# A change to a kernel

A Trainium2 kernel in raw Bass. Each change is traced through the code before it is run; then its result is given, and at the end why.

## The inputs

From the reference program:

~~~python
D_MODEL = 1024
BATCH = 1
SEQ = 1024
DEPTH = 1
GRID_W = 64
CTX_LEN = 256
HEAD_DIM = 64
A_HEADS = 8
A_KV_HEADS = 2
A_WINDOW = 128
A_BLOCK = 128
B_HEADS = 8
NA_MAX_KH = 8
NA_KW = 16
NA_ROW_BLOCK = 2
A_WIDTH = A_HEADS * HEAD_DIM
A_KV_WIDTH = A_KV_HEADS * HEAD_DIM
B_WIDTH = B_HEADS * HEAD_DIM
MIX_WIDTH = A_WIDTH + B_WIDTH
IN_COLS = A_WIDTH + 2 * A_KV_WIDTH + 3 * B_WIDTH
FFN_HIDDEN = -(-8 * D_MODEL // (3 * 256)) * 256
N_MOD = 6
ROPE_BASE = 10000.0
EPS = 1e-6
CHUNK = 64
N_MIXERS = 4
GLA_HEADS = 4
GLA_DK = (D_MODEL // 2) // GLA_HEADS
GLA_DV = D_MODEL // GLA_HEADS
GLA_GATE_RANK = 16
GLA_TAU = 16.0
GLA_IN = 2 * GLA_HEADS * GLA_DK + 2 * GLA_HEADS * GLA_DV + GLA_GATE_RANK
POOL_WINDOWS = (2, 4, 8, 16)
POOL_GROUPS = len(POOL_WINDOWS)
POOL_GW = D_MODEL // POOL_GROUPS
SSD_DINNER = 2 * D_MODEL
SSD_HEADDIM = 64
SSD_HEADS = SSD_DINNER // SSD_HEADDIM
SSD_GROUPS = 4
SSD_HPG = SSD_HEADS // SSD_GROUPS
SSD_STATE = 128
SSD_CONV = 4
SB_HEADS = 16
def setup_inputs(seed=0):
    out = dict(first_inputs(seed))
    for name, value in second_inputs(seed + 1).items():
        if name != "x":
            out[name + "_2"] = value
    return out
def setup_inputs(seed=0):
    import zlib
    import numpy as np
    out = dict(_drawn_inputs(seed))
    spreads = {}
    factors = {'norm1_g': 3.813,
     'qn_a': 8.0,
     'kn_a': 8.0,
     'sink_a': 8.0,
     'qn_b': 8.0,
     'kn_b': 8.0,
     'rpb_b': 8.0,
     'on_a': 3.027,
     'on_b': 3.03,
     'ffn_norm_w_2': 4.519,
     'final_norm_w_2': 2.851,
     'gla_norm_w_2': 5.305,
     'ffn_conv_b_2': 4.504}
    for name, (base, spread) in spreads.items():
        noise = np.random.default_rng([zlib.crc32(name.encode()), seed]).standard_normal(out[name].shape)
        drawn = base * np.exp(spread * noise) if base else spread * noise
        out[name] = __import__('jax').numpy.asarray(drawn.astype(out[name].dtype))
    for name, factor in factors.items():
        out[name] = (out[name] * factor).astype(out[name].dtype)
    return out
~~~

## The kernel

This version passes the check below. Parts that the changes do not touch are left out, as marked.

~~~python
from contextlib import ExitStack
import numpy as np
import concourse.bass as bass
from concourse import mybir
F = mybir.dt.float32
R = mybir.dt.float32r
BF = mybir.dt.bfloat16
ALU = mybir.AluOpType
ACT = mybir.ActivationFunctionType
AX = mybir.AxisListType.X
KB = 1024
BIG = 1.0e30
C_ID, C_ONE, C_BLK, C_PERM, C_SUF, C_DV, C_ML, C_MR = [128 * i for i in range(8)]
C_IND = 1024
C_EPS = 1026
C_N = 1032
# ... lines 17 to 22 left out
NPAIR, NSLAB, NHID = 22, 44, 22
# ... lines 24 to 30 left out
DNG = [4, 2, 4, 4, 4, 4]
# ... lines 32 to 51 left out
        self.sem, self.at, self.n = sem, {}, 0
    def mark(self, event):
        self.n += 1
        assert self.at.setdefault(event, self.n) == self.n, event
        return self.sem, 1
    def __call__(self, event):
        return self.sem, self.at[event]
class Landing:
    def __init__(self, sems, per=1):
        self.sems, self.per = sems, per
    def inc(self, n):
        return self.sems[n % len(self.sems)], 16
# ... lines 64 to 67 left out
        self.n, self.i, self.of, self.back, self.held = n, 0, {}, [[] for _ in range(n)], None
# ... lines 69 to 75 left out
        self.of[name], self.back[j] = j, list(back)
# ... lines 77 to 90 left out
def slab_of(kind, m=0):
    return PLAN.index((kind, m))
def slab_src(T, s):
    kind, m = PLAN[s]
# ... lines 95 to 101 left out
UNITS = [("k", 0, True)] + [("k", m, False) for m in range(4)] + [("q", m, True) for m in range(4)]
UNITS += [("v", m, False) for m in range(5)] + [("q", m, False) for m in range(4)]
NU = len(UNITS)
ROPED, VALUES = 8, 13
TURNS = [_u for _u in range(NU) if UNITS[_u][2]]
# ... lines 107 to 133 left out
def build(nc, T, out):
    o = 16512
    def at(name, off, shape, dt):
        return nc.alloc_sbuf_tensor_at(name, shape, dt, offset=off)
    cst = at("cst", o, [128, C_N], F); o += C_N * 4
# ... lines 139 to 153 left out
    A_RAW, A_W = o, o + 12 * KB
# ... lines 155 to 157 left out
    AH = o
# ... lines 159 to 162 left out
    wb_at = [A_W, A_W + 4 * KB, A_W + 8 * KB, A_W + 12 * KB, V + 44 * KB, V + 48 * KB]
# ... lines 164 to 178 left out
    ID = cst[:, C_ID:C_ID + 128]
    EPS = cst[:, C_EPS:C_EPS + 1]
    ONE = cst[:, C_ONE:C_ONE + 128]
    P_QB, P_KA, P_KB, P_V = U, U + 16 * KB, U + 21 * KB, U + 41 * KB
    P_QA, P_CS = U + 66 * KB, U + 82 * KB
    P_SQ, P_RS, P_RP = U + 90 * KB, U + 95 * KB, U + 100 * KB
# ... lines 185 to 194 left out
    qa = at("qa", P_QA, [128, 4, 1024], F)
    cs = at("cs", P_CS, [128, 2, 1024], F)
    sq = at("sq", P_SQ, [128, 1280], F)
    rs = at("rs", P_RS, [128, 1280], F)
# ... lines 199 to 204 stand in the diff
    pt = at("pt", AH + 11 * KB, [128, 2, 2, 7, 128], R)
    qs = [at(f"qs{z}", a, [128, 1024], R) for z, a in enumerate([A_W, AH + 25 * KB])]
    qx = at("qx", A_W + 8 * KB, [128, 1024], R)
    kh = [at(f"kh{z}", a, [128, 1280], R) for z, a in enumerate([A_RAW, AH + 29 * KB])]
    kl = [at(f"kl{z}", a, [128, 1280], R) for z, a in enumerate([A_RAW + 5 * KB, AH + 41 * KB])]
    osq = at("osq", AH + 62 * KB, [128, 512], F)
    ii = at("ii", AH + 39 * KB, [128, 64], F)
# ... lines 212 to 249 left out
    with ExitStack() as ctx:
        S = [ctx.enter_context(nc.psum_tensor(f"S{i}", [128, 1024], F)) for i in range(3)]
# ... lines 252 to 261 left out
        l_x, l_raw, l_mod, l_mr, l_bias = (landing("l_" + n, k) for n, k in
                                           (("x", 8), ("raw", 3), ("mod", 4), ("mr", 3), ("bias", 2)))
# ... lines 264 to 268 left out
        made, summed, turned = signal("made"), signal("summed"), signal("turned")
        mod_made, l_turn = signal("mod_made"), landing("l_turn", 1, 8)
        scored, weighed, joined, swung = signal("scored"), signal("weighed"), signal("joined"), signal("swung")
        gated, held_g, kv_made, o_made = signal("gated"), signal("held_g"), signal("kv_made"), signal("o_made")
        a_set, a_sq, a_ln, a_rs, a_aff = (signal("a_" + n) for n in ("set", "sq", "ln", "rs", "aff"))
# ... lines 274 to 278 left out
        d_nrm, d_rp, d_set, d_ot, d_nm, d_pl = (signal("d_" + n) for n in ("nrm", "rp", "set", "ot", "nm", "pl"))
# ... lines 280 to 286 left out
        SL, ML, BANK = Slots(3), Slots(2), {}
# ... lines 288 to 325 left out
        def row_free(f, s):
            if f == "f2":
                return a_ub(("f2", s))
            return a_act(("f1", s)) if s < 2 else d_mul(("f1", 1, s - 2))
# ... lines 330 to 336 stand in the diff
                return (qa if rope else qb)[:, m, :], 1024
            return (ka[:, :] if rope else kb[:, m, :]), 1280
        def tensor_program(e):
            def step(w, name, kt, mm, k, j, hi, lo, jc=None, cx=None, each=None, parts=(0, 1, 2)):
                for n in parts:
# ... lines 342 to 344 left out
                    first, last = k == 0 and n == 0, k == kt - 1 and n == 2
                    lhs = wt[:, w % 2, k, 0:mm]
                    e.matmul(S[j][0:mm, 0:512], lhs, x[:, k, 0:512], start=first, stop=last)
                    i = e.matmul(S[j][0:mm, 512:1024], lhs, x[:, k, 512:1024], start=first, stop=last)
                    if cx is not None:
                        i = e.matmul(M[jc][0:mm, 0:256], lhs, cx[n // 2][:, k, :], start=first, stop=last)
# ... lines 351 to 380 left out
            def gemm_pair(names, ws, ready, ready_lo, backs, backs_c=(None, None), cx=None, mms=(128, 128), fill=(), both=4, warm=0):
# ... lines 382 to 390 left out
                def run_hi(a, k):
                    e.wait_ge(*ready(k))
                    if cx is not None:
                        e.wait_ge(*a_hh(("inc", k)))
# ... lines 395 to 397 left out
                def run_lo(a, k):
                    e.wait_ge(*ready_lo(k))
                    if cx is not None:
                        e.wait_ge(*d_hl(("inc", k)))
# ... lines 402 to 422 left out
            j = SL.take(e, "ms", (a_ln, "ms"))
            jc = ML.take(e, "ms", (a_ln, "ms"))
# ... lines 425 to 434 left out
            for k in range(8):
# ... lines 436 to 439 left out
                e.matmul(M[jc][:, 0:256], ONE, xq[:, a, 1024:1280], start=k == 0, stop=k == 7).then_inc(*summed.mark(("ms", k)))
# ... lines 441 to 447 left out
            def unit_sums(u, j=None):
# ... lines 449 to 471 left out
                i.then_inc(*summed.mark(u))
# ... lines 473 to 476 left out
            for s in range(2, NU):
# ... lines 478 to 481 left out
                if s == NU - 1:
# ... lines 483 to 486 left out
            last_sum = SL.take(e, ("sum", NU - 1), (a_ln, NU - 1))
# ... lines 488 to 504 left out
            def join(i):
                s = i % 2
                e.wait_ge(*d_ot(i))
                if i == 0:
                    e.wait_ge(*d_set("ii"))
                e.matmul(S[s][:, 960:1024], ot[:, i % 2, :], ii[:, :], start=True, stop=True).then_inc(*joined.mark(i))
# ... lines 511 to 543 left out
            def turn_weights(i):
# ... lines 545 to 547 left out
                for half in range(2):
# ... lines 549 to 552 left out
                    for x in tiles:
                        i_ = e.transpose(bank[k][:, 128 * (x - 4 * half):128 * (x - 4 * half) + 128],
                                         pp[:, i % 3, 128 * x:128 * x + 128], ID)
# ... lines 556 to 566 left out
                    e.wait_ge(*p_v(n))
                for x, v in enumerate([8, 9] + [k0 // 128 + x for x in range(nt - 2)]):
                    i_ = e.matmul(M[i % 2][:, 0:256], vh[:, n % 2, v, :], pt[:, i % 2, :, x, :], start=x == 0, stop=x == nt - 1)
                i_.then_inc(*weighed.mark(i))
# ... lines 571 to 577 stand in the diff
                    if i < NI + 2:
                        e.wait_ge(*a_exp(i - 2))
                    e.wait_ge(*a_out(i - 6))
                    if i >= NI + 2:
# ... lines 582 to 604 left out
            def sum_squares(tag):
                a = 0 if tag == "out" else 1
                j = SL.take(e, tag, (a_ln, (tag, 1)))
# ... lines 608 to 610 left out
                for c, r in enumerate(HALF):
                    e.wait_ge(*a_sq((tag, 7, c)))
                    e.matmul(S[j][:, r], ONE, sqt[:, a, r], start=False, stop=True).then_inc(*summed.mark((tag, c)))
# ... lines 614 to 667 left out
            def ffn(f, dn):
# ... lines 669 to 691 left out
                def down(g, m, j, k, halves=(0, 1)):
# ... lines 693 to 699 left out
                    for n_, (wt, x) in enumerate(((hi, fh[a % 8]), (lo, fh[a % 8]), (hi, fl[a % 8]))):
                        if n_ == 2 and m == 0:
                            e.wait_ge(*p_fl((dn, a)))
                        first, last = k == 0 and n_ == 0, k == DNG[g] - 1 and n_ == 2
# ... lines 704 to 794 left out
            def head_sums(h):
                j = SL.take(e, ("hs", h), (a_ln, ("hs", h)))
                e.wait_ge(*p_gsq(h))
                e.matmul(S[j][:, 0:512], cst[:, C_DV:C_DV + 128], gsq[:, 0, 0:512], start=True, stop=True)
                e.matmul(S[j][:, 512:1024], cst[:, C_DV:C_DV + 128], gsq[:, 0, 512:1024], start=True, stop=True).then_inc(*summed.mark(("hs", h)))
# ... lines 800 to 827 left out
        def scalar_program(e):
            def split_hi(w):
# ... lines 830 to 839 left out
                e.activation(flat(wh[:, w % 2, :, :])[:, 0:n], raw[:, w % 3, 0:n], ACT.Copy).then_inc(*w_hi.mark(w))
            e.wait_ge(*l_const(0))
            e.activation(csl[:, :], csl[:, :], ACT.Silu).then_inc(*a_set.mark("csl"))
            e.activation(idb[:, :], ID, ACT.Copy)
            e.activation(mlb[:, :], cst[:, C_ML:C_ML + 128], ACT.Copy)
            e.activation(mrb[:, :], cst[:, C_MR:C_MR + 128], ACT.Copy).then_inc(*a_set.mark("masks"))
            for k in range(8):
# ... lines 847 to 850 left out
                if k >= 3:
                    e.wait_ge(*summed(("ms", k - 3)))
                e.activation(xq[:, k % 3, :], xw[:, k, :], ACT.Square).then_inc(*a_sq.mark(("ms", k)))
            j, jc = SL.of["ms"], ML.of["ms"]
            e.wait_ge(*summed(("ms", 7)))
            e.activation(rs[:, 0:1024], S[j][:, :], ACT.Ln, bias=EPS)
            e.activation(rs[:, 1024:1280], M[jc][:, 0:256], ACT.Ln, bias=EPS).then_inc(*a_ln.mark("ms"))
            e.wait_ge(*a_ln("ms"))
            e.activation(rs[:, :], rs[:, :], ACT.Exp, scale=-0.5).then_inc(*a_rs.mark("ms"))
            split_hi(0)
            split_hi(1)
            for k in range(8):
                xk = xw[:, k, :]
                e.wait_ge(*d_xr(k))
                e.activation(xk[:, 0:1024], xk[:, 0:1024], ACT.Identity, bias=mv[:, M_MOD + k:M_MOD + k + 1]).then_inc(*a_aff.mark(k))
                e.activation(xk[:, 1024:1280], xk[:, 1024:1280], ACT.Identity,
                             bias=mv[:, M_CMOD + k:M_CMOD + k + 1]).then_inc(*a_aff.mark(("c", k)))
                e.wait_ge(*a_aff(k))
                e.activation(hh[:, k, :], xk[:, 0:1024], ACT.Copy).then_inc(*a_hh.mark(("in", k)))
                e.wait_ge(*a_aff(("c", k)))
                e.activation(hch[:, k, :], xk[:, 1024:1280], ACT.Copy).then_inc(*a_hh.mark(("inc", k)))
            def unit_norm(u):
                kind, m, rope = UNITS[u]
                j = SL.of["sum", u]
                if kind == "v":
                    jc, c = ML.of["sum", u], 128 * m
                    e.wait_ge(*turned(u))
                    if m == 0:
                        e.wait_ge(*d_mr(31))
                    e.activation(vv[:, 0:8, c:c + 128], S[j][:, :].rearrange("p (a b) -> p a b", b=128), ACT.Copy)
                    e.activation(vv[:, 8:10, c:c + 128], M[jc][:, 0:256].rearrange("p (a b) -> p a b", b=128), ACT.Copy).then_inc(*a_vv.mark(u))
                    return
                dst, w = unit_tile(u)
                e.wait_ge(*d_ev(u))
                if u > 0:
                    if UNITS[u - 1][0] != "v":
                        e.wait_ge(*summed(u - 1))
# ... lines 888 to 893 stand in the diff
                if u == VALUES + 1:
                    e.wait_ge(*p_rope(ROPED))
                rs = unit_rs(u)
                i = e.activation(rs[:, 0:1024], S[j][:, :], ACT.Ln, bias=EPS)
                i.then_inc(*a_ln.mark(u))
                last = u
# ... lines 900 to 909 stand in the diff
            unit_norm(0)
            split_hi(3)
            e.wait_ge(*l_cb(0))
            e.activation(cb[:, :], cb[:, :], ACT.Silu).then_inc(*a_set.mark("cb"))
            for s in range(2, NU):
                if s == NU - 1:
                    e.wait_ge(*made(NU - 2))
                    e.wait_ge(*p_rope(ROPED))
                    e.activation(qs[0][0:64, :], qa[0:64, 0, :], ACT.Copy).then_inc(*a_k.mark(("q", 0)))
                    e.activation(kh[0][0:64, :], ka[0:64, :], ACT.Copy).then_inc(*a_k.mark(("k", 0)))
                unit_norm(s - 1)
                if s + 2 < NU:
                    split_hi(s + 2)
                if s == VALUES:
                    e.wait_ge(*a_vv(VALUES - 1))
                    e.wait_ge(*p_rope(ROPED))
                    for n in range(2):
                        e.activation(vh[:, n, :, 0:64], vv[:, :, 64 * n:64 * n + 64], ACT.Copy).then_inc(*a_k.mark(("v", n)))
            e.wait_ge(*l_sink(0))
            e.activation(snk[:, 8:16], snk[:, 0:8], ACT.Copy, scale=-1.0).then_inc(*a_set.mark("sink"))
            unit_norm(NU - 1)
            def out_square(n, b, got):
# ... lines 932 to 936 left out
                else:
                    e.wait_ge(*d_set("ii"))
                e.activation(osq[:, :], (oa, ob)[n][:, b, :], ACT.Square, accum_out=oss[:, c:c + 1]).then_inc(*a_osq.mark(("sq", c)))
            def out_ln(n):
                o8 = slice(8 * n, 8 * n + 8)
                e.wait_ge(*a_osq(("sq", 8 * n + 7)))
                e.activation(ors[:, o8], oss[:, o8], ACT.Ln, bias=EPS, scale=1.0 / 512).then_inc(*a_osq.mark(("ln", n)))
            def out_exp(n):
                o8 = slice(8 * n, 8 * n + 8)
                e.wait_ge(*a_osq(("ln", n)))
                e.activation(ors[:, o8], ors[:, o8], ACT.Exp, scale=-0.5).then_inc(*a_osq.mark(("r", n)))
            for i in range(NI + 4):
                if i < NI:
                    n, kind, h, p, b, k0, L = ITEMS[i]
                    if kind == "b" and b == 0:
                        e.wait_ge(*l_bias(h))
                        e.activation(bt[h % 2][:, :], bt[h % 2][:, :], ACT.Copy, scale=-1.0).then_inc(*a_bt.mark(h))
                if i >= 4:
                    n, kind, h, p, b, k0, L = ITEMS[i - 4]
                    if kind == "a" and b % 4 == 3:
                        c = 8 * (n % 4) + b - 3
                        e.wait_ge(*a_exp(i - 4))
                        e.activation(dsn[:, c:c + 4], nmx[:, c:c + 4], ACT.Exp, bias=snk[:, h:h + 1]).then_inc(*a_sink.mark((n, b // 4)))
                if 1 <= i <= NI:
                    k0, L = ITEMS[i - 1][5:]
                    nt = (256 + L + 127) // 128
                    for half in range(1 + LAST_HALF[i - 1]):
# ... lines 964 to 969 left out
                        e.activation(flat(pt[:, (i - 1) % 2, 0, 4 * half:4 * half + x, :]), src, ACT.Copy).then_inc(*a_pt.mark((i - 1, half)))
                if i < NI:
                    n, kind, h, p, b, k0, L = ITEMS[i]
                    c, w = b + 8 * (n % 4), 256 + L
                    e.wait_ge(*d_nm(i))
                    if i >= 3:
# ... lines 976 to 995 stand in the diff
                        out_square(1, b, (15, 0) if b == 0 else None)
                if i == NI + 2:
                    split_hi(FIRST["out"] + 1)
                    e.preload_act_table_set("natural_log")
            w0 = FIRST["out"]
            def turn_out(k):
                g = vec[:, V_ONA + k:V_ONA + k + 1]
                for half in range(2):
                    e.wait_ge(*turned(("out", k, half)))
                    e.activation(hh[:, k, HALF[half]], turned_out(k, half), ACT.Copy, scale=g).then_inc(*a_hh.mark(("out", k, half)))
# ... lines 1006 to 1019 left out
            def rstd(tag, dst):
                j = SL.of[tag]
                for c, r in enumerate(HALF):
                    e.wait_ge(*summed((tag, c)))
                    e.activation(dst[:, r], S[j][:, r], ACT.Ln, bias=EPS).then_inc(*a_ln.mark((tag, c)))
                for c, r in enumerate(HALF):
                    e.wait_ge(*a_ln((tag, c)))
                    e.activation(dst[:, r], dst[:, r], ACT.Exp, scale=-0.5).then_inc(*a_rs.mark((tag, c)))
            def normed(tag):
                rstd(tag, rs2)
                for c, r in enumerate(HALF):
                    e.wait_ge(*d_y((tag, 0, c)))
                    e.activation(hh[:, 0, r], tt_[:, TT[tag, 0], r], ACT.Copy).then_inc(*a_hh.mark((tag, 0) if c else (tag, 0, 0)))
                for k in range(1, 8):
                    e.wait_ge(*d_y((tag, k)))
                    e.activation(hh[:, k, :], tt_[:, TT[tag, k], :], ACT.Copy).then_inc(*a_hh.mark((tag, k)))
# ... lines 1036 to 1046 left out
            def block_hi(f, w0, n):
# ... lines 1048 to 1055 left out
                e.activation(flat(wbh[wslot(f, n)][:, :, :])[:, 0:x.shape[1]], x, ACT.Copy).then_inc(*w_hi.mark((f, n)))
# ... lines 1057 to 1066 left out
            def part_hi(f, part, j):
# ... lines 1068 to 1072 left out
                e.activation(th[part][:, j, :], src, ACT.Copy).then_inc(*a_th.mark((f, part, j)))
            def keep(f, t):
# ... lines 1075 to 1079 left out
                e.activation(cp1[:, q % 2, :], quarter(q, p), ACT.Copy).then_inc(*a_cp.mark((f, q)))
# ... lines 1081 to 1084 left out
            def tap(q, s):
# ... lines 1086 to 1092 left out
                e.activation(buf[:, s, :], ub[:, 2 * (q % 2) + s, 2:1026], ACT.Identity, scale=vec[:, V_CW + 88 + n:V_CW + 89 + n],
                             bias=vec[:, V_CB + n:V_CB + n + 1]).then_inc(*a_tap.mark(("f2", q, s)))
# ... lines 1095 to 1257 left out
            for m in range(4):
# ... lines 1259 to 1262 left out
                e.activation(gq[:, m, :], S[SL.of[w]][:, :], ACT.Copy, scale=float(128 ** -0.5)).then_inc(*a_q.mark(m))
            def form(k):
# ... lines 1265 to 1267 left out
                e.activation(hh[:, k, :], vo_part(k), ACT.Copy).then_inc(*a_hh.mark(("go", k)))
            for m in range(8):
# ... lines 1270 to 1278 left out
                e.activation(gt2[:, m % 2, :], S[SL.of[w]][:, :], ACT.Silu).then_inc(*a_gate.mark(m))
# ... lines 1280 to 1287 left out
        def vector_program(e):
# ... lines 1289 to 1291 left out
            last = None
            for n in range(16 - NPM):
# ... lines 1294 to 1296 left out
                for i in range(2):
                    c = (M_RAW, M_CMOD)[i] + NPM + n
                    if last is not None:
                        e.wait_ge(*d_mod(last))
                    last = (n, i)
                    e.tensor_tensor_reduce(mjk[:, :], mtl[:, n, :], crow[:, i, :], 1.0, 0.0, ALU.mult, ALU.add,
                                           mv[:, c:c + 1]).then_inc(*d_mod.mark(last))
            mp = M[ML.of["mod"]][:, 0:2 * NPM].rearrange("p (m c) -> p c m", c=2)
            e.wait_ge(*d_mod(last))
            e.tensor_tensor(mv[:, M_MOD + NPM:M_MOD + 16], mv[:, M_RAW + NPM:M_RAW + 16], vec[:, V_BMOD + NPM:V_BMOD + 16], ALU.add)
            e.tensor_tensor(mv[:, M_CMOD + NPM:M_CMOD + 16], mv[:, M_CMOD + NPM:M_CMOD + 16], vec[:, V_BMOD + NPM:V_BMOD + 16], ALU.add)
            e.wait_ge(*mod_made(NPM - 1))
            e.tensor_tensor(mv[:, M_MOD:M_MOD + NPM], mp[:, 0, :], vec[:, V_BMOD:V_BMOD + NPM], ALU.add)
            e.tensor_tensor(mv[:, M_CMOD:M_CMOD + NPM], mp[:, 1, :], vec[:, V_BMOD:V_BMOD + NPM], ALU.add).then_inc(*d_mv.mark("cmod"))
            e.wait_ge(*d_mv("cmod"))
            e.scalar_tensor_tensor(mv[:, M_G1:M_G1 + 8], mv[:, M_MOD + 8:M_MOD + 16], 1.0, vec[:, V_N1:V_N1 + 8],
                                   ALU.add, ALU.mult).then_inc(*d_mv.mark("g1"))
            e.wait_ge(*d_mv("g1"))
            e.scalar_tensor_tensor(mv[:, M_GC:M_GC + 8], mv[:, M_CMOD + 8:M_CMOD + 16], 1.0, vec[:, V_N1:V_N1 + 8],
                                   ALU.add, ALU.mult).then_inc(*d_mv.mark("gc"))
            e.wait_ge(*d_mv("gc"))
            e.wait_ge(*a_rs("ms"))
            def scaled(k):
                xk = xw[:, k, :]
                e.scalar_tensor_tensor(xk[:, 0:1024], xk[:, 0:1024], mv[:, M_G1 + k:M_G1 + k + 1], rs[:, 0:1024], ALU.mult, ALU.mult)
                e.scalar_tensor_tensor(xk[:, 1024:1280], xk[:, 1024:1280], mv[:, M_GC + k:M_GC + k + 1], rs[:, 1024:1280],
                                       ALU.mult, ALU.mult).then_inc(*d_xr.mark(k))
            scaled(0)
            for k in range(8):
# ... lines 1326 to 1330 left out
                e.wait_ge(*a_hh(("inc", k)))
                e.tensor_tensor(hcl[:, k, :], xk[:, 1024:1280], hch[:, k, :].bitcast(F), ALU.subtract).then_inc(*d_hl.mark(("inc", k)))
            def unit_take(u):
                kind, m, rope = UNITS[u]
                e.wait_ge(*made(u))
                if kind == "v":
                    d = (vt if m % 2 else sq)[:, :]
                    if m == 0:
                        e.wait_ge(*summed(u - 1))
                    elif m == 1:
                        e.wait_ge(*d_nrm(u - 2))
                    else:
                        e.wait_ge(*turned(u - 2))
                else:
                    d = unit_tile(u)[0]
                if kind != "q":
                    e.tensor_copy(d[:, 1024:1280], M[ML.of[u]][:, 0:256]).then_inc(*d_ev.mark(("c", u)))
                e.tensor_copy(d[:, 0:1024], S[SL.of[u]][:, :]).then_inc(*d_ev.mark(u))
            def unit_norm(u):
                kind, m, rope = UNITS[u]
                if kind == "v":
                    return
                dst, w = unit_tile(u)
                if kind == "k":
                    g = vec[:, V_KA:V_KA + 1] if rope else vec[:, V_KB:V_KB + 1]
                else:
                    g = mv[:, M_QA:M_QA + 1] if rope else mv[:, M_QB:M_QB + 1]
                e.wait_ge(*a_rs(u))
                e.wait_ge(*d_ev(u))
                e.scalar_tensor_tensor(dst[:, 0:w], dst[:, 0:w], g, unit_rs(u)[:, 0:w], ALU.mult, ALU.mult).then_inc(*d_nrm.mark(u))
            def unit_rope(u):
                if not UNITS[u][2]:
                    return
                e.wait_ge(*l_turn(TURNS.index(u)))
                if u == 0:
                    e.wait_ge(*l_cs(0))
                x = rp[TURNS.index(u) % 2]
                e.tensor_tensor(x[:, :], x[:, :], cs[:, 1, :], ALU.mult).then_inc(*d_rp.mark(u))
            def mod_rows(s):
                for n in range(4 * s - 4, 4 * s):
# ... lines 1371 to 1376 left out
                    e.tensor_tensor_reduce(r, r, cb[:, :], 1.0, 0.0, ALU.mult, ALU.add, mv[:, c:c + 1]).then_inc(*d_mr.mark(n))
            unit_take(0)
            unit_take(1)
            unit_norm(0)
            mod_rows(1)
# ... lines 1382 to 1399 stand in the diff
                                ALU.add).then_inc(*d_mv.mark("mod"))
                e.wait_ge(*d_mv("mod"))
                e.scalar_tensor_tensor(mv[:, M_G2:M_G2 + 8], mv[:, M_MOD + 32:M_MOD + 40], 1.0, vec[:, V_N2:V_N2 + 8],
                                       ALU.add, ALU.mult).then_inc(*d_mv.mark("g2"))
            def take_out(i):
                n, kind, h, p, b, k0, L = ITEMS[i]
                if b % 4 == 3:
                    c, half = 8 * (n % 4) + b - 3, b // 4
                    if kind == "a":
                        e.wait_ge(*a_sink((n, half)))
                        e.tensor_tensor(den[:, c:c + 4], den[:, c:c + 4], dsn[:, c:c + 4], ALU.add).then_inc(*d_rdn.mark(("d", n, half)))
# ... lines 1411 to 1416 left out
            for i in range(NI + 4):
                if i >= 4:
                    take_out(i - 4)
                if i < NI:
# ... lines 1421 to 1432 left out
                    else:
                        e.tensor_reduce(nm, D[:, 0:256], AX, ALU.min).then_inc(*d_nm.mark(("r", i)))
                        e.wait_ge(*d_nm(("r", i)))
                        if b == 0:
# ... lines 1437 to 1446 stand in the diff
                    for half in range(1 + LAST_HALF[i - 1]):
                        x = min(4, nt - 4 * half)
                        k = BANK[i - 1, half]
                        src = S[2][:, 512 * k:512 * k + 128 * x]
# ... lines 1451 to 1453 left out
                if 2 <= i < NI + 2:
# ... lines 1455 to 1457 left out
                    e.tensor_reduce(ot[:, i % 2, :], M[i % 2][:, 0:256].rearrange("p (a b) -> p b a", b=128), AX, ALU.add).then_inc(*d_ot.mark(i - 2))
# ... lines 1459 to 1464 left out
            def weight_sums(f, q, parts):
                a, b = rf[2 * q % 4], rf[(2 * q + 1) % 4]
                a11, a12, a21, a22 = a[:, 0:512], a[:, 512:1024], b[:, 0:512], b[:, 512:1024]
                for p in parts:
                    if p == 5:
# ... lines 1470 to 1473 left out
                        i = e.tensor_tensor(s1t[:, q % 2, :], a21, a22, ALU.add)
# ... lines 1475 to 1486 left out
            def residual(m, w, res, gate, halves):
                j = SL.of[w]
                for c, r in enumerate(HALF if halves else (slice(0, 1024),)):
                    e.wait_ge(*made(("half", w) if halves and c == 0 else w))
                    x = xt[:, m, r]
                    if gate is not None:
                        i = e.scalar_tensor_tensor(x, S[j][:, r], gate, x, ALU.mult, ALU.add)
                    else:
                        i = e.tensor_tensor(x, S[j][:, r], x, ALU.add)
                    i.then_inc(*d_res.mark((res, c) if halves else res))
            def normed(tag, gain):
                def scaled(k):
                    if k == 0:
                        for c, r in enumerate(HALF):
                            e.wait_ge(*a_rs((tag, c)))
# ... lines 1502 to 1528 left out
            def part_sums(f, tag, gain, shifted):
                def scaled(k):
                    e.wait_ge(*l_keep(k + (8 if f == "f2" else 0)))
                    if k == 0:
                        for c, r in enumerate(HALF):
                            e.wait_ge(*a_rs((tag, c)))
# ... lines 1535 to 1548 left out
                for j in range(4):
# ... lines 1550 to 1553 left out
                    e.tensor_tensor(tf["t2"][:, j, :], tf["t3"][:, j, :], a0, ALU.add).then_inc(*d_t.mark((f, "t2", j)))
# ... lines 1555 to 1561 left out
            def quarter_sum(f, t):
# ... lines 1563 to 1567 left out
                if p == 2:
                    e.wait_ge(*a_cp((f, q)))
                    e.tensor_tensor(quarter_dst(f, q, 11), cp1[:, s, :], quarter(q, 2), ALU.add).then_inc(*d_c.mark((f, q, 11)))
# ... lines 1571 to 1630 left out
            def ffn(f, dn, tag, gain, gate):
# ... lines 1632 to 1671 left out
                for g, m in DOWN:
                    t = down_at(g, m)
                    last = g == len(DNG) - 1
# ... lines 1675 to 1686 left out
            e.memset(glr[:, :], 1.0).then_inc(*d_set.mark("glr"))
            e.wait_ge(*made(wl_))
            e.wait_ge(*d_set("glr"))
            e.tensor_copy(glr[0:16, :], S[SL.of[wl_]][0:16, :]).then_inc(*d_gt.mark(wl_))
            Z = S[SL.of["decay"]][:, 0:512]
            def turn_kv(w):
                kind, m = PLAN[w]
                if kind == "gk":
# ... lines 1695 to 1697 left out
                    e.tensor_tensor(d, S[SL.of["turn", w]][:, :].rearrange("p (a b) -> p a b", b=128), d, ALU.mult).then_inc(*d_kd.mark(m))
            for n in range(12):
# ... lines 1700 to 1709 left out
                e.tensor_copy(gt2[:, n % 2, :], S[SL.of[w]][:, :]).then_inc(*d_gt.mark(w))
                if n > 0:
                    turn_kv(w - 1)
            def state(h, c):
# ... lines 1714 to 1719 left out
                else:
# ... lines 1721 to 1723 left out
                    i = e.scalar_tensor_tensor(gst[:, n % 8, :], gst[:, (n - 1) % 8, :], ege[:, h, c:c + 1], M[n % 2][:, 0:256],
                                               ALU.mult, ALU.add)
                i.then_inc(*d_st.mark(n))
            def head_norm(h):
                e.wait_ge(*a_rs(("hs", h)))
# ... lines 1729 to 1757 left out
            for c, r in enumerate(HALF):
                e.wait_ge(*a_rs(("out", c)))
# ... lines 1760 to 1763 left out
        def gpsimd_program(e):
# ... lines 1765 to 1773 left out
            def unit_rope(u):
# ... lines 1775 to 1777 left out
                x = unit_tile(u)[0][:, 0:1024]
                e.wait_ge(*l_turn(TURNS.index(u)))
# ... lines 1780 to 1784 left out
                e.tensor_tensor(x, x, rp[TURNS.index(u) % 2][:, :], ALU.add).then_inc(*p_rope.mark(u))
            split_lo(2)
            split_lo(3)
            for s in range(2, NU):
                if s >= 3:
                    unit_rope(s - 3)
                if s + 2 < NU:
                    split_lo(s + 2)
                if s == VALUES + 1:
# ... lines 1794 to 1797 left out
            def head_in(n):
# ... lines 1799 to 1801 left out
                if n == 1:
                    e.wait_ge(*made(NU - 1))
                    e.wait_ge(*p_rope(ROPED))
                else:
                    e.wait_ge(*scored(8 * (n - 2) + 7))
                    i = 8 * (n - 1) - 1
# ... lines 1808 to 1815 stand in the diff
                e.tensor_tensor(qx[own, :], src[own, :], qs[z][own, :].bitcast(F), ALU.subtract).then_inc(*p_k.mark(("ql", n) if with_k else n))
                if with_k:
                    k = kb[:, p - 4, :] if kind == "b" else ka[:, :]
                    e.tensor_copy(kh[z][own, :], k[own, :]).then_inc(*p_k.mark(("kh", n)))
                    e.wait_ge(*p_k(("kh", n)))
                    e.tensor_tensor(kl[z][own, :], k[own, :], kh[z][own, :].bitcast(F), ALU.subtract).then_inc(*p_k.mark(n))
                e.wait_ge(*p_k(n))
            def value_in(n):
# ... lines 1824 to 1826 left out
                if n == 8:
                    e.wait_ge(*a_vv(VALUES))
# ... lines 1829 to 1860 left out
            def square(tag, k):
# ... lines 1862 to 1867 left out
                else:
                    e.wait_ge(*p_x2((tag, k - 1)))
                    e.tensor_tensor(x2[:, :], x2[:, :], sqt[:, a, :], ALU.add).then_inc(*p_x2.mark((tag, k)))
# ... lines 1871 to 1938 left out
            def read_out():
                h, c = lag.pop(0)
                if c == 15:
                    e.wait_ge(*a_gsq(h))
                    e.tensor_tensor(gsq[:, 0, :], gsq[:, 0, :], gsq[:, 1, :], ALU.add).then_inc(*p_gsq.mark(h))
# ... lines 1944 to 1967 left out
        def sync_program(e):
            def load_slab(s, freed=None):
# ... lines 1970 to 1972 left out
                e.dma_start(raw[:, s % 3, 0:n], src).then_inc(*l_raw.inc(s))
            def load_mod(n):
                landed, i = mod_landing(n)
                e.dma_start(mtl[:, n, :], T["w_modT"][n]).then_inc(*landed.inc(i))
            def load_block(m):
                e.dma_start(mpe[:, m, :], T["w_mod0"][m]).then_inc(*l_hl.inc(m))
            e.dma_start(cst[:, :], T["cst"]).then_inc(*l_const.inc(0))
            e.dma_start(vec[:, :], T["vec"]).then_inc(*l_const.inc(0))
            e.dma_start(csl[:, :], T["cc"]).then_inc(*l_const.inc(0))
            e.dma_start(crow[:, 0, :], T["c_row"].to_broadcast([128, 1024])).then_inc(*l_crow.inc(0))
            e.dma_start(crow[:, 1, :], T["cx_row"].to_broadcast([128, 1024])).then_inc(*l_crow.inc(0))
# ... lines 1984 to 1986 left out
            for k in range(8):
                e.dma_start(xw[:, k, :], T["xT"][k]).then_inc(*l_x.inc(k))
# ... lines 1989 to 1999 left out
            e.dma_start(cs[:, :, :], T["cs"]).then_inc(*l_cs.inc(0))
            def load_mr(n):
                if n >= 3:
                    e.wait_ge(*d_mr(n - 3))
                e.dma_start(mr[:, n % 3, :], T["w_modT"][16 - NPM + n]).then_inc(*l_mr.inc(n))
            def turn_unit(u):
# ... lines 2006 to 2026 stand in the diff
                own, other = slice(64 * z, 64 * z + 64), slice(64 - 64 * z, 128 - 64 * z)
                if n < 1:
                    e.wait_ge(*d_k(("q", n)))
                else:
# ... lines 2031 to 2038 left out
            e.wait_ge(*made(NU - 1))
            head_in(1)
            for h in range(2):
                e.dma_start(bt[h][:, :], T["bias"][h]).then_inc(*l_bias.inc(h))
            for i in range(NI):
                n, kind, h, p, b, k0, L = ITEMS[i]
                if b == 7 and kind == "b" and h + 2 < 8:
                    e.wait_ge(*d_nm(i))
                    e.dma_start(bt[h % 2][:, :], T["bias"][h + 2]).then_inc(*l_bias.inc(h + 2))
# ... lines 2048 to 2060 left out
            for k in range(8):
                e.dma_start(xt[:, k, :], T["xT"][k][:, 0:1024]).then_inc(*l_xt.inc(k))
            def load_rf(f, r):
# ... lines 2064 to 2066 left out
                e.dma_start(rf[r % 4][:, 0:n], src).then_inc(*l_rf.inc(load_index(f, r)))
            def keep_x(f, res, k):
                e.wait_ge(*d_res(res_event((res, k), k)))
                e.dma_start(T["keep" + f[1]][k], xt[:, k, :]).then_inc(*l_keep.inc(k + (8 if f == "f2" else 0)))
            def store_hidden(f, q, parts=(0, 1)):
                for s in parts:
# ... lines 2073 to 2077 left out
                    e.dma_start(T["hid" + f[1]][a], (pr if f == "f1" else tv)[:, s, :]).then_inc(*l_hid.inc(a + (NHID if f == "f2" else 0)))
            def load_hidden(f, a):
# ... lines 2080 to 2082 left out
                e.dma_start(ff[a % 8][:, :], T["hid" + f[1]][a]).then_inc(*l_hl.inc(hidden_index(f, a)))
            def load_x(f, k):
                last = NPAIR - 1
                if f == "f1":
# ... lines 2087 to 2089 left out
                    elif k < 6:
                        e.wait_ge(*d_mul((f, last, 21)))
                    else:
                        e.wait_ge(*l_hid(NHID - 2 + k - 6))
                elif k < 4:
                    e.wait_ge(*d_tap((f, last - 1 + k // 2, k % 2, 1)))
                elif k < 6:
                    e.wait_ge(*d_mul((f, last, k - 4)))
                    e.wait_ge(*d_tap((f, last, 1, 1)))
                else:
                    e.wait_ge(*l_hid(2 * NHID - 2 + k - 6))
                    e.wait_ge(*d_mul((f, last, 1)))
                e.wait_ge(*l_keep(k + (8 if f == "f2" else 0)))
                e.dma_start(xt[:, k, :], T["keep" + f[1]][k]).then_inc(*l_xt.inc(k + (8 if f == "f1" else 24)))
# ... lines 2104 to 2115 left out
            def ffn(f):
                last = NPAIR - 1
# ... lines 2118 to 2126 left out
                for a in range(8):
                    if a in (0, 2, 6):
                        e.wait_ge(*made((f, AT[last, {0: 2, 2: 6, 6: 7}[a]])))
# ... lines 2130 to 2184 left out
        SL, ML, BANK = Slots(3), Slots(2), {}
# ... lines 2186 to 2248 left out
def layout(i):
    f = np.float32
    A = {}
    cst, cs = constants()
# ... lines 2253 to 2316 left out
~~~

## The check

Each version is built for the chip and then run in the instruction-level simulator with its race detector on. The run must end, and the outputs must be finite and agree with the reference within bounds. A version can fail by a data race, a semaphore race, a deadlock, NaN or inf, wrong values, a read of memory that it has not written, or a refusal by the build. The simulator fills memory that was never written with NaN and refuses most reads of bytes that still belong to an earlier tile.

## Change 1, to the kernel above

~~~diff
--- before.py
+++ after.py
@@ -199,6 +199,7 @@
     rp = [at(f"rp{z}", P_RP + 4 * KB * z, [128, 1024], F) for z in range(2)]
     vt = at("vt", P_RS, [128, 1280], F)
     rsq = at("rsq", P_CS, [128, 1024], F)
+    rsl = at("rsl", A_W + 4 * KB, [128, 1024], F)
     xw = at("xw", P_V, [128, 8, 1280], F)
     xq = at("xq", P_KA, [128, 3, 1280], F)
     pp = at("pp", AH, [128, 3, 896], F)
@@ -330,7 +331,7 @@
         def turned_out(k, half):
             return S[SL.of["turn"]][:, HALF[half]] if k == 0 else M[ML.of["turn", k, half]][:, :]
         def unit_rs(u):
-            return rsq if u > VALUES else rs
+            return rsl if u == NU - 1 else rsq if u > VALUES else rs
         def unit_tile(u):
             kind, m, rope = UNITS[u]
             if kind == "q":
@@ -571,7 +572,7 @@
             for i in range(NI + 4):
                 if i < NI:
                     scores(i)
-                    if i == 0:
+                    if i == 1:
                         unit_sums(NU - 1, last_sum)
                         e.wait_ge(*d_set("pad"))
                 else:
@@ -888,6 +889,8 @@
                     else:
                         e.wait_ge(*turned(u - 1))
                 e.activation(sq[:, 0:w], dst[:, 0:w], ACT.Square).then_inc(*a_sq.mark(u))
+                if u == NU - 1:
+                    return
                 e.wait_ge(*summed(u))
                 if u > 0:
                     e.wait_ge(*d_nrm(max(v for v in range(u) if UNITS[v][0] != "v")))
@@ -900,10 +903,6 @@
                 if kind == "k":
                     last = ("c", u)
                     e.activation(rs[:, 1024:1280], M[ML.of["sum", u]][:, 0:256], ACT.Ln, bias=EPS).then_inc(*a_ln.mark(last))
-                if u < NU - 1:
-                    unit_exp(u, last)
-            def unit_exp(u, last):
-                w, rs = unit_tile(u)[1], unit_rs(u)
                 e.wait_ge(*a_ln(last))
                 e.activation(rs[:, 0:w], rs[:, 0:w], ACT.Exp, scale=-0.5).then_inc(*a_rs.mark(u))
             split_hi(2)
@@ -976,20 +975,25 @@
                         e.wait_ge(*turned((i - 3, LAST_HALF[i - 3])))
                     e.activation(pp[:, i % 3, 0:w], S[i % 2][:, 0:w], ACT.Exp, bias=nmx[:, c:c + 1], scale=-1.0,
                                  accum_out=den[:, c:c + 1]).then_inc(*a_exp.mark(i))
-                    if i == 1:
-                        unit_exp(NU - 1, NU - 1)
+                    if i == 0:
+                        e.wait_ge(*summed(NU - 1))
+                        e.activation(rsl[:, :], S[SL.of["sum", NU - 1]][:, :], ACT.Copy).then_inc(*a_ln.mark(NU - 1))
                 if i >= 4:
                     n, kind, h, p, b, k0, L = ITEMS[i - 4]
                     e.wait_ge(*joined(i - 4))
                     if i == 4:
-                        e.wait_ge(*d_nrm(NU - 1))
+                        e.wait_ge(*d_nrm(NU - 2))
                     e.activation((oa if kind == "a" else ob)[:, b, 64 * h:64 * h + 64], S[i % 2][:, 960:1024],
                                  ACT.Copy).then_inc(*a_out.mark(i - 4))
                 if 68 <= i < 76:
                     out_square(0, i - 68, (7, 1) if i == 68 else None)
                 if i == 76:
                     out_ln(0)
+                    e.wait_ge(*a_ln(NU - 1))
+                    e.activation(rsl[:, :], rsl[:, :], ACT.Ln, bias=EPS).then_inc(*a_ln.mark("last"))
                     out_exp(0)
+                    e.wait_ge(*a_ln("last"))
+                    e.activation(rsl[:, :], rsl[:, :], ACT.Exp, scale=-0.5).then_inc(*a_rs.mark(NU - 1))
                 if i == NI:
                     split_hi(FIRST["out"])
                     for b in range(4):
@@ -1382,18 +1386,18 @@
             for s in range(2, NU):
                 if s >= 3:
                     unit_rope(s - 3)
-                unit_norm(s - 1)
+                if s < NU - 1:
+                    unit_norm(s - 1)
                 if s == NU - 1:
                     e.wait_ge(*a_k(("q", 0)))
                     e.tensor_tensor(qx[0:64, :], qa[0:64, 0, :], qs[0][0:64, :].bitcast(F), ALU.subtract).then_inc(*d_k.mark(("q", 0)))
                     e.wait_ge(*a_k(("k", 0)))
                     e.wait_ge(*w_lo(NU - 1))
                     e.tensor_tensor(kl[0][0:64, :], ka[0:64, :], kh[0][0:64, :].bitcast(F), ALU.subtract).then_inc(*d_k.mark(0))
+                    unit_norm(s - 1)
                 unit_take(s)
                 if s <= 8:
                     mod_rows(s)
-            e.memset(pp[:, :, 832:896], 0.0).then_inc(*d_set.mark("pad"))
-            e.tensor_tensor(ii[:, :], cst[:, C_ID:C_ID + 64], cst[:, C_ID + 64:C_ID + 128], ALU.add).then_inc(*d_set.mark("ii"))
             def mod_rest():
                 e.wait_ge(*d_mr(31))
                 e.tensor_tensor(mv[:, M_MOD + 16:M_MOD + 48], mv[:, M_RAW + 16:M_RAW + 48], vec[:, V_BMOD + 16:V_BMOD + 48],
@@ -1437,10 +1441,14 @@
                             e.wait_ge(*a_bt(h))
                         e.tensor_tensor_reduce(D[:, 256:w], D[:, 256:w], bt[h % 2][:, B_COL[b]:B_COL[b] + L], 1.0, nm,
                                                ALU.add, ALU.min, nm).then_inc(*d_nm.mark(i))
-                    if i == 2:
-                        unit_norm(NU - 1)
+                    if i == 0:
+                        e.memset(pp[:, :, 832:896], 0.0).then_inc(*d_set.mark("pad"))
+                    if i == 1:
+                        e.tensor_tensor(ii[:, :], cst[:, C_ID:C_ID + 64], cst[:, C_ID + 64:C_ID + 128], ALU.add).then_inc(*d_set.mark("ii"))
                     if i == 8:
                         mod_rest()
+                    if i == 80:
+                        unit_norm(NU - 1)
                 if 1 <= i <= NI:
                     k0, L = ITEMS[i - 1][5:]
                     nt = (256 + L + 127) // 128
@@ -1808,8 +1816,8 @@
                     e.wait_ge(*p_out((ITEMS[i - 4][0], ITEMS[i - 4][4] // 4)))
                     if 79 <= i < 111:
                         e.wait_ge(*p_osc((0, (i - 79) // 4)))
-                if kind == "b" and n == 8:
-                    e.wait_ge(*d_nrm(NU - 1))
+                if kind == "b" and n in (8, 14):
+                    e.wait_ge(*d_nrm(NU - 2 if n == 8 else NU - 1))
                 with_k = kind == "b" or n == 1
                 e.tensor_copy(qs[z][own, :], src[own, :]).then_inc(*p_k.mark(("qh", n)))
                 e.wait_ge(*p_k(("qh", n)))
@@ -2006,21 +2014,24 @@
                 k = TURNS.index(u)
                 x = ka[:, 0:1024] if UNITS[u][0] == "k" else qa[:, UNITS[u][1], :]
                 e.wait_ge(*d_nrm(u))
+                if k > 0:
+                    e.wait_ge(*l_turn(k - 1))
                 if k > 1:
                     e.wait_ge(*p_rope(TURNS[k - 2]))
+                rows, turned_rows = x, rp[k % 2]
                 for b in range(8):
-                    e.dma_start(rp[k % 2][16 * b:16 * b + 16, :], x[16 * (b ^ 1):16 * (b ^ 1) + 16, :]).then_inc(*l_turn.inc(0))
+                    e.dma_start(turned_rows[16 * b:16 * b + 16, :], rows[16 * (b ^ 1):16 * (b ^ 1) + 16, :]).then_inc(*l_turn.inc(0))
             n = 0
             for s in range(3, FIRST["out"]):
                 if s == 5:
                     e.wait_ge(*d_hl(("inc", 7)))
                     e.dma_start(cb[:, :], T["c_row"].to_broadcast([128, 1024])).then_inc(*l_cb.inc(0))
                 load_slab(s, w_lo(s - 3))
-                if s - 6 in TURNS:
-                    turn_unit(s - 6)
                 while n < min(32, 3 + 4 * (s - 5)):
                     load_mr(n)
                     n += 1
+                if s - 6 in TURNS:
+                    turn_unit(s - 6)
             e.dma_start(snk[:, 0:8], T["sink"].to_broadcast([128, 8])).then_inc(*l_sink.inc(0))
             def head_in(n):
                 kind, z = HEADS[n][0], n % 2
~~~

### Trace

1. Hunks in order.
   - `rsl` is new: 4 KiB at `A_W + 4*KB`.
   - `unit_rs(17)` becomes `rsl`.
   - TensorE: `unit_sums(17)` and the `pad` wait move from trip 0 to trip 1.
   - ScalarE: `unit_norm(17)` returns after its Square, and `unit_exp` is folded back in.
   - ScalarE trip 0 copies the sum bank to `rsl`. Trip 76 does Ln and Exp on it. The first `a_out` waits `d_nrm(16)`.
   - VectorE: `unit_norm(16)` moves behind the head 0 subtractions, `pad` to trip 0, `ii` to trip 1, and `unit_norm(17)` to trip 80.
   - GpSimd: n=8 waits `d_nrm(16)` and n=14 waits `d_nrm(17)`.
   - Sync: `l_turn(k-1)` is waited, and `turn_unit` follows the `load_mr` loop.

2. Numbers. UNITS: u0 is k roped, 1-4 k, 5-8 q roped, 9-13 v, 14-17 q. So NU=18, VALUES=13 and TURNS=[0,5,6,7,8].

3. Are the bytes of `rsl` free? `qs[0]` takes A_W to +4K and `qx` takes +8K to +12K, so +4K to +8K lies between them. The offsets fit two 4 KiB `wh` slots, which puts `rsl` on the slot of odd w, last filled for slab 17. Its readers are the matmuls of unit 17 and the low split. ScalarE writes `rsl` after `summed(17)`, which needs `a_sq(17)`, which follows `d_ev(17)`, which follows `made(17)`. The old readers are done. The next printed user is `split_hi(FIRST["out"] + 1)` at i == NI+2, long after trip 80; ScalarE has by then waited `d_nm` of items past 80. Tensors declared in lines 212 to 249 are not visible.

4. Does the new early return drop a needed wait? Gone with it are `summed(17)` and `d_nrm(16)`. The first is re-waited in trip 0. The second guarded overwriting `rsq`, which unit 17 no longer writes. The first `oa` write at trip 4 waits `d_nrm(16)`, the last reader of `rsq`. `sq` is read by the sums of 17, and ScalarE has already waited `summed(17)`. Closed.

5. Names in the folded function: `w`, `rs` and `last` are all set before `e.wait_ge(*a_ln(last))`. For k units `last = ("c", u)`; otherwise it is u. Behaviour for u<17 is unchanged.

6. Order at the loop start. TensorE: scores(0), scores(1), sums(17), `pad` wait, then the turning of item 0. ScalarE trip 0: `d_nm(0)`, Exp(0), `summed(17)`, Copy S -> `rsl`. VectorE trip 0: scored(0), `d_nm(0)`, `pad`. Can this block? scores(1) uses S[1], and its exact waits are left out; item 1 belongs to the same head, and nothing printed makes it need ScalarE's trip 1. `pad` needs scored(0), and nothing from ScalarE's trip 1. No cycle shows.

7. Which slot holds `last_sum`? Scores use `S[i % 2]` and the turned weights use S[2]. In the passing version the sums followed scores(0), so S[0] would have destroyed item 0's scores. If it were S[1], the move would destroy scores(1). `Slots.take` and the intermediate takes are partly left out, so the slot cannot be counted. S[2] fits both placements, since the weights of item 0 are first turned after scores(1), where ScalarE's trip 1 copies them.

8. With S[2], is the Copy ordered before turn_weights(0)? Earlier, Ln read the bank before Exp(0) in ScalarE's queue, so a wait on `a_exp(0)` alone covered it; ScalarE is strict FIFO, as the Trainium skill's PSUM page says. Now the Copy sits behind Exp(0), and `a_exp(0)` no longer covers it. Only a wait on `a_ln(17)` does. `a_ln(NU - 1)` is the declared back event of the slot, but the waits of `turn_weights` are in left-out lines 545 to 552. The point stays open; were that wait absent, transposes would meet the Copy in one PSUM bank.

9. `pad` and `ii`. Item widths are 256+L. The memset covers columns 832:896, a region that Exp of an 832-wide item does not write. The memset follows scored(0), hence `made(17)`, so anything under `pp` is no longer read. `ii` is made in VectorE trip 1. `join(0)` and `out_square` wait `d_set("ii")`, and join of item 0 comes later than trip 1. Closed.

10. The late norm. ScalarE trip 76: `a_ln(17)`, Ln in place marking "last", `out_exp(0)`, wait "last", Exp in place marking `a_rs(17)`. The values are the same as before, with an fp32 copy between. VectorE trip 80 waits `a_rs(17)`, and ScalarE reaches it with `d_nm(76)`, which VectorE has already given. No cycle.

11. Who reads qb[:,3]? Heads 14 and 15, as `p - 4` steps once per two heads. `head_in(14)` waits `scored(103)` and then `d_nrm(17)` from trip 80, which exists by then. Heads 8 to 13 read units 14, 15 and 16, covered by `d_nrm(16)`. Closed by `n in (8, 14)`.

12. VectorE s=17: `a_k(("q",0))` and `a_k(("k",0))` need `made(16)` and `p_rope(8)`. `p_rope(8)` comes from GpSimd s=11. `w_lo(17)` comes from GpSimd s=15. None needs `d_nrm(16)`. ScalarE's unit_norm(16) follows its two k/q copies and does not wait on the moved norm. No deadlock.

13. Sync order. s=6 loads mr 3..6; load 6 waits `d_mr(3)`, given by `mod_rows(1)`. Then turn 0. s=7 loads 7..10, waiting `d_mr(7)` from VectorE s=2, which precedes its rope of unit 0 at s=3. s=8 waits `d_mr(11)` from s=3, whose `l_turn(0)` was issued at s=6. s=11 waits `d_mr(23)` from s=6, then turns unit 5. s=12 waits `d_mr(27)` from s=7. s=13 loads 31, waiting `d_mr(28)` from s=8, after rope 5, issued at s=11. Closed.

14. `l_turn` is one semaphore counting eight DMAs per turn. The DMA page warns that two DMAs in flight on one semaphore can fill each other's count. Waiting `l_turn(k-1)` before the next group prevents this between groups; the eight within a group are waited as a whole, 128 per turn. The `rows` and `turned_rows` names alias the same slices. Improvement only.

15. Weighing: every printed dependency of the move closes. The riskiest new access is the Copy from the sum bank after Exp(0). Its reading side closes with `e.wait_ge(*summed(NU - 1))`, while the order against the next writer rests on left-out waits. The forecast is a pass, with a PSUM race on that bank as the main alternative.

Verdict before the run: it passes the check (chance of passing: 66 in 100).

### Result

The version passed the check. It also gave the right result on a Trainium2 chip.

## Why change 1 passed

A near version failed with a semaphore race:

~~~text
SemaphoreRace: SP (I-25798) increments semaphore 166:l_turn0 from 384 to 400 and is not ordered after Pool (I-24230)'s wait for it >= 384, which can be met by SP (I-25784) (incremented it to 272), SP (I-25785) (incremented it to 288), SP (I-25786) (incremented it to 304), SP (I-25787) (incremented it to 320), SP (I-25788) (incremented it to 336), SP (I-25789) (incremented it to 352), SP (I-25790) (incremented it to 368), SP (I-25791) (incremented it to 384) and also by SP (I-25785) (incremented it to 288), SP (I-25786) (incremented it to 304), SP (I-25787) (incremented it to 320), SP (I-25788) (incremented it to 336), SP (I-25789) (incremented it to 352), SP (I-25790) (incremented it to 368) [cut]
~~~

From that version to this one:

~~~diff
--- before.py
+++ after.py
@@ -2015,4 +2015,6 @@
                 x = ka[:, 0:1024] if UNITS[u][0] == "k" else qa[:, UNITS[u][1], :]
                 e.wait_ge(*d_nrm(u))
+                if k > 0:
+                    e.wait_ge(*l_turn(k - 1))
                 if k > 1:
                     e.wait_ge(*p_rope(TURNS[k - 2]))
~~~

The easiest place to break is `l_turn`, built as `landing("l_turn", 1, 8)`: one semaphore, eight DMAs of 16 per turn. Turns end at 128, 256, 384, 512 and 640. GpSimd and VectorE wait with `e.wait_ge(*l_turn(TURNS.index(u)))`; for unit 6 that is 384.

The near version lacked the two lines `if k > 0:` and `e.wait_ge(*l_turn(k - 1))`. SP instructions I-25784 to I-25791 raise the count from 256 to 384, which is turn 2. I-25798 takes it to 400, the first DMA of turn 3. SP could issue it after `d_nrm(7)` and `p_rope(5)`, neither of which requires turn 2 to have landed. Part of turn 3 could then fill the 384 while a DMA of turn 2 was outstanding, so `rp[0]` might be read incomplete. The cut list likely ends with I-25798.

The message shows the rule: an increment that a `>=` wait did not count, but by which it can also be met in place of a counted one, must be ordered after that wait or after the increments that the wait counted. The Trainium skill's DMA page describes the same hazard for DMAs in flight that share a semaphore. With the wait, SP issues turn 3 only once all eight increments of turn 2 are complete, so only they can meet 384. The kernel before the change also lacked the wait and passed; the printed lines do not show what ordered it there.

The trace in hindsight. The forecast was right. Step 14 decided it: it found the shared count and `l_turn(k-1)` as the line that keeps groups apart. Its "Improvement only" is false: the near version, without that wait, fails with a semaphore race. These counts hold on recount: `scored(103)` in step 11, `w_lo(17)` at s=15 in step 12, and the `d_mr` indices in step 13.

Steps 3, 7, 8 and 9 rested partly on left-out lines: the `wh` layout, the slot of `last_sum`, the waits of `turn_weights` and the place of the joins. The pass shows no race or wrong value from these in the simulator. It speaks against S[1] for the sums, and the Copy to `rsl` is ordered before the bank's reuse, by a line that is not printed.

To carry over. When successive groups of DMAs count on one semaphore and their issue is moved, check that the next group's first DMA is ordered after the waits for the previous group's count or after that group's increments, for example by having the issuer wait for the full count; a wait on an older consumer such as `p_rope(TURNS[k - 2])` does not give that.
